# A change to a kernel

A Trainium2 kernel in Tile. Each change is traced through the code before it is run; then its result is given, and at the end why.

## The inputs

From the reference program:

~~~python
D_MODEL = 1024
BATCH = 1
SEQ = 512
DEPTH = 2
DEC_BATCH = 1
DEC_SEQ = 256
PAST_LEN = 128
GRID_W = 64
D_FF = 2816
N_MOD = 9
LRU_W = 384
LRU_BLOCKS = 6
LRU_BS = LRU_W // LRU_BLOCKS
LRU_C = 8.0
CONV_W = 4
RWKV_HEADS = 4
RWKV_HD = 64
RWKV_W = RWKV_HEADS * RWKV_HD
W_LORA = 64
A_LORA = 64
G_LORA = 128
RWKV_IN = 3 * RWKV_W + W_LORA + A_LORA + G_LORA
ATT_HEADS = 6
ATT_KV = 2
ATT_G = ATT_HEADS // ATT_KV
ATT_HD = 64
ATT_Q = ATT_HEADS * ATT_HD
ATT_KVW = ATT_KV * ATT_HD
Q_BLOCK = 128
ROPE_THETA = 10000.0
ROPE_PAIRS = ATT_HD // 4
D_MIX = LRU_W + RWKV_W + ATT_Q
D_IN = 2 * LRU_W + RWKV_IN + ATT_Q + 2 * ATT_KVW
NORM_EPS = 1e-6
GN_EPS = 64e-5
kernel_name = "hybrid_bidir_hymba_encoder"
~~~

The reference program's inputs, by name, type and shape:

~~~text
x_prompt: float32 [1, 512, 1024]
x_sample: float32 [1, 256, 1024]
c_prompt: float32 [1, 1024]
c_sample: float32 [1, 1024]
w_ada: float32 [2, 1024, 9216]
b_ada: float32 [2, 9216]
norm_g: float32 [2, 3, 1024]
ffn_w_in: float32 [2, 2, 1024, 5632]
ffn_w_out: float32 [2, 2, 2816, 1024]
w_mix_in: float32 [2, 1024, 2432]
w_mix_out: float32 [2, 1024, 1024]
lru_conv_w: float32 [2, 4, 384]
lru_conv_b: float32 [2, 384]
lru_w_gate_a: float32 [2, 2, 6, 64, 64]
lru_b_gate_a: float32 [2, 2, 384]
lru_w_gate_x: float32 [2, 2, 6, 64, 64]
lru_b_gate_x: float32 [2, 2, 384]
lru_lambda: float32 [2, 2, 384]
rwkv_mu: float32 [2, 1024]
rwkv_w_up: float32 [2, 2, 64, 256]
rwkv_w0: float32 [2, 2, 256]
rwkv_a_up: float32 [2, 64, 256]
rwkv_a0: float32 [2, 2, 256]
rwkv_g_up: float32 [2, 128, 256]
rwkv_k_k: float32 [2, 256]
rwkv_k_a: float32 [2, 256]
rwkv_r_k: float32 [2, 4, 64]
rwkv_ln_g: float32 [2, 256]
rwkv_ln_b: float32 [2, 256]
attn_q_norm: float32 [2, 64]
attn_k_norm: float32 [2, 64]
~~~

## The kernel

This version passes the check below. Parts that the changes do not touch are left out, as marked.

~~~python
from contextlib import ExitStack
import concourse.bass as bass
import concourse.tile as tile
from concourse import mybir
from concourse._compat import with_exitstack
F32 = mybir.dt.float32
F32R = mybir.dt.float32r
I32 = mybir.dt.int32
AF = mybir.ActivationFunctionType
ALU = mybir.AluOpType
AX = mybir.AxisListType
DM = 1024
KD = 8
SP, SS = 512, 256
T = SP + SS
SEQS = ((0, SP), (SP, SS))
DEPTH = 2
NF = 22
GROUPS = ((0, 6), (6, 6), (12, 5), (17, 5))
NORM_EPS = 1e-6
GN_EPS = 64e-5
EV = (1, 2)
DEC = 0.6065306597126334
SHUF = [i ^ 16 for i in range(32)]
P_BADA, P_NG, P_CW, P_CB, P_BA, P_BX, P_LAM = 0, 72, 96, 108, 111, 117, 123
P_MU, P_W0, P_A0, P_KK, P_KA, P_RK, P_LG, P_LB, P_QN, P_KN = 129, 137, 141, 145, 147, 149, 151, 153, 155, 156
NPRM = 157
C_ID, C_BLK, C_ONE, C_SMF, C_SMB, C_M1F, C_M1B, C_LVF, C_LVB, C_B2 = 0, 128, 256, 384, 512, 640, 672, 704, 832, 960
NCST = 962
NSLOT = (19, 19)
MAGIC = float(0x5F3759DF)
SLACK = 0.6
LOOK = 1
NW = (4, 2)
class Thread:
    def __init__(self, gen, dense, prio):
        self.gen, self.dense, self.prio = gen, dense, prio
        self.ready, self.cond, self.done = 0.0, None, False
class Sched:
    def __init__(self, ratio):
        self.t, self.threads, self.ratio, self.debt = 0.0, [], ratio, 0.0
    def spawn(self, gen, dense=False, prio=0):
        th = Thread(gen, dense, prio)
        th.ready = self.t
        self.threads.append(th)
        return th
    def step(self, th):
        try:
            r = next(th.gen)
        except StopIteration:
            th.done = True
            self.threads.remove(th)
            return
        th.cond = None
        if callable(r):
            th.cond = r
        else:
            th.ready = self.t + r
    def run(self):
        while self.threads:
            act = [th for th in self.threads if th.cond is None or th.cond()]
            assert act, "stuck"
            now = [th for th in act if th.ready <= self.t + 1e-9]
            if not now:
                self.t = min(th.ready for th in act)
                continue
            dn = sorted((th for th in now if th.dense), key=lambda h: (h.prio() if callable(h.prio) else h.prio, h.ready))
            sn = sorted((th for th in now if not th.dense), key=lambda h: (h.prio() if callable(h.prio) else h.prio, h.ready))
            t0 = self.t
            if sn and (self.debt <= SLACK or not dn):
                self.step(sn[0])
                self.debt += (self.t - t0) * self.ratio
            else:
                self.step(dn[0])
                self.debt = max(0.0, self.debt - (self.t - t0))
class Seq:
    def __init__(self, i):
        self.i = i
        self.o, self.n = SEQS[i]
        self.nch = self.n // 64
        self.nt = self.n // 128
@with_exitstack
def trunk_kernel(ctx, tc, xT, cT, wada, wfi, wfo, wmi, wmo, prm, gatew, loraw, cst, rope, scanm, outT, dbg=None):
    nc = tc.nc
    V, A, G, PE = nc.vector, nc.scalar, nc.gpsimd, nc.tensor
    sch = Sched(1.0)
    const = ctx.enter_context(tc.tile_pool(name="const", bufs=1))
    wsp = ctx.enter_context(tc.tile_pool(name="wsp", bufs=NW[0]))
    wraw = ctx.enter_context(tc.tile_pool(name="wraw", bufs=NW[1]))
    adap = ctx.enter_context(tc.tile_pool(name="ada", bufs=2))
    sl = [ctx.enter_context(tc.tile_pool(name=f"slots{i}", bufs=NSLOT[i])) for i in range(2)]
    sm = ctx.enter_context(tc.tile_pool(name="small", bufs=5))
    tiny = ctx.enter_context(tc.tile_pool(name="tiny", bufs=8))
    psd = ctx.enter_context(tc.tile_pool(name="psd", bufs=4, space=bass.MemoryType.PSUM))
    pss = ctx.enter_context(tc.tile_pool(name="pss", bufs=4, space=bass.MemoryType.PSUM))
    dram = ctx.enter_context(tc.tile_pool(name="dram", bufs=1, space=bass.MemoryType.DRAM))
    def slot(q, name, w=None, dt=F32):
        return sl[q.i].tile([128, 2, w or q.n], dt, name=name, tag="s")
    def dbank(n=512, name="db"):
        return psd.tile([128, n], F32, name=name, tag="d")
    def sbank(n=512, name="sb"):
        return pss.tile([128, n], F32, name=name, tag="m")
    def small(w, name="m"):
        t = sm.tile([128, SP + 4], F32, name=name, tag="m")
        return t[:, 0:w]
    def tn(w, name="t"):
        return tiny.tile([128, w], F32, name=name, tag="t")
    def dump(name, q, ap):
        if dbg is not None and name in dbg:
            nc.sync.dma_start(out=dbg[name][:, q.o:q.o + q.n], in_=ap)
    def mm(out, lhsT, rhs, start=True, stop=True):
        PE.matmul(out, lhsT, rhs, start=start, stop=stop, skip_group_check=True)
        k, m, n = lhsT.shape[0], lhsT.shape[-1], rhs.shape[-1]
        if rhs.dtype == F32R:
            sch.t += (n / 2.4 if n >= 256 else 213) * 1e-3
        else:
            conc = 1.0
            if m <= 32:
                conc = 4.0
            elif m <= 64:
                conc = 2.0
            sch.t += max(4 * max(n, m) / 2.4 / conc, 33.0) * 1e-3
    def trp(out, src, idn):
        PE.transpose(out, src, idn)
        sch.t += 0.11
    cs = const.tile([128, NCST], F32, name="cs")
# ... lines 127 to 134 left out
    eye32 = const.tile([128, 32], F32, name="eye32")
    for q in range(4):
        G.tensor_copy(eye32[32 * q:32 * q + 32, :], ident[32 * q:32 * q + 32, 32 * q:32 * q + 32])
    cc = const.tile([128, KD, 2], F32, name="cc")
    nc.sync.dma_start(out=cc, in_=cT)
    sc = const.tile([128, KD, 32], F32, name="sc")
    G.memset(sc, 0.0)
    th_c = const.tile([128, KD, 2], F32, name="th_c")
    A.activation(out=th_c, in_=cc, func=AF.Tanh, scale=0.5)
    V.scalar_tensor_tensor(out=th_c, in0=th_c, scalar=1.0, in1=cc, op0=ALU.add, op1=ALU.mult)
    V.tensor_scalar(sc[:, :, 0:2], th_c, 0.5, None, ALU.mult)
    pr = [const.tile([128, NPRM], F32, name=f"pr{l}") for l in range(DEPTH)]
    nc.sync.dma_start(out=pr[0], in_=prm[0])
    def new_x(q):
        q.xd = [slot(q, f"x{k}") for k in range(4)]
        q.x = [q.xd[k // 2][:, k % 2, :] for k in range(KD)]
    PS, SS_ = Seq(0), Seq(1)
    for q in (PS, SS_):
        new_x(q)
        q.osp = [dram.tile([3, 128, 2, q.n], F32, name=f"osp{q.i}{l}") for l in range(DEPTH)]
        q.xsp = [dram.tile([4, 128, 2, q.n], F32, name=f"xsp{q.i}{l}") for l in range(DEPTH)]
# ... lines 156 to 158 left out
    rp = const.tile([128, 2, SP], F32, name="rp")
    smk = const.tile([128, SP], F32, name="smk")
    gw = const.tile([128, 12, 64], F32, name="gw")
    lw = const.tile([128, 768], F32, name="lw")
    modT = [const.tile([128, 9, KD, 2], F32, name=f"mod{l}") for l in range(DEPTH)]
    scl = [const.tile([128, 3, KD, 2], F32, name=f"scl{l}") for l in range(DEPTH)]
    gat = [const.tile([128, 3, KD, 2], F32, name=f"gat{l}") for l in range(DEPTH)]
    mods_done = set()
    def ada(l, m, lat):
        ps = sbank(256, name="adaps")
        for k in range(KD):
            for jj in range(2):
                u = adap.tile([128, 512], F32, name="adaw", tag="adaw")
                nc.sync.dma_start(out=u, in_=wada[l * 9 + m, k][:, jj * 512:jj * 512 + 512])
                for j in range(2):
                    r = 64 * jj + 32 * j
                    mm(ps[r:r + 32, :], sc[:, k, :], u[:, j * 256:j * 256 + 256], start=(k == 0), stop=(k == KD - 1))
                yield lat
        t = small(256, name="adat")
        V.transpose(out=t, in_=ps)
        V.tensor_tensor(out=modT[l][:, m], in0=t.rearrange("p (a s) -> p a s", s=32)[:, :, 0:2],
                        in1=pr[l][:, P_BADA + m * 8:P_BADA + m * 8 + 8].unsqueeze(2).to_broadcast([128, KD, 2]), op=ALU.add)
        i, w = divmod(m, 3)
        if w == 1:
            V.scalar_tensor_tensor(out=scl[l][:, i], in0=modT[l][:, m], scalar=1.0,
                                   in1=pr[l][:, P_NG + i * 8:P_NG + i * 8 + 8].unsqueeze(2).to_broadcast([128, KD, 2]),
                                   op0=ALU.add, op1=ALU.mult)
        if w == 2:
            V.tensor_scalar(gat[l][:, i], modT[l][:, m], 1.0 if i == 1 else 0.25, None, ALU.mult)
        mods_done.add((l, m))
    def ada_rest():
        for l in range(DEPTH):
            for m in (1, 0, 2, 4, 3, 5, 7, 6, 8):
                if (l, m) not in mods_done:
                    yield from ada(l, m, 2.0)
    def wload(src, n):
        raw = wraw.tile([128, 1024], F32, name="wr", tag="wr")[:, :n]
        nc.sync.dma_start(out=raw, in_=src)
        hi = wsp.tile([128, 1024], F32R, name="wh", tag="wh")
        lo = wsp.tile([128, 1024], F32R, name="wl", tag="wl")
        A.activation(out=hi[:, :n], in_=raw, func=AF.Copy)
        V.tensor_tensor(out=lo[:, :n], in0=raw, in1=hi[:, :n].bitcast(F32), op=ALU.subtract)
        return hi, lo
    def weight_list():
        for l in range(DEPTH):
            for fi in range(2):
                if fi == 1:
                    for mt in range(19):
                        yield wmi[l, mt], 1024
                    for m in range(8):
                        yield wmo[l, m], 1024
                prev = None
                for f0, nf in GROUPS:
                    for p in range(f0, f0 + nf):
                        yield wfi[l, fi, 2 * p], 1024
                        yield wfi[l, fi, 2 * p + 1], 1024
                        if prev is not None:
                            for m in range(8):
                                yield wfo[l, fi, m, :, prev[0] * 128:(prev[0] + prev[1]) * 128], prev[1] * 128
                            prev = None
                    prev = (f0, nf)
                for m in range(8):
                    yield wfo[l, fi, m, :, prev[0] * 128:(prev[0] + prev[1]) * 128], prev[1] * 128
    def wget(q):
        while len(q.wq) < LOOK + 1:
            nx = next(q.wl, None)
            if nx is None:
                break
            q.wq.append(wload(*nx))
        return q.wq.pop(0)
    def mm3(out, w, xs, every):
        wh, wl = w
        nk = len(xs)
        for q, (xh, xl) in enumerate(xs):
            for i, (a, b) in enumerate(((wh, xh), (wh, xl), (wl, xh))):
                mm(out, a[:, q * 128:q * 128 + 128], b, start=(q == 0 and i == 0), stop=(q == nk - 1 and i == 2))
            if q % every == every - 1:
                yield 0.0
    def split(hi, lo, src):
        A.activation(out=hi, in_=src, func=AF.Copy)
        V.tensor_tensor(out=lo, in0=src, in1=hi.bitcast(F32), op=ALU.subtract)
    def rsqrt(out, v, n):
        sh = tiny.tile([128, n], I32, name="sh", tag="t")
        V.tensor_scalar(sh, v.bitcast(I32), 1, None, ALU.logical_shift_right)
        y = tn(n, name="y0")
        V.tensor_scalar(y.bitcast(I32), sh, -1.0, MAGIC, ALU.mult, ALU.add)
        t = tn(n, name="nt")
        for k in range(3):
            V.tensor_tensor(out=t, in0=y, in1=y, op=ALU.mult)
            V.scalar_tensor_tensor(out=t, in0=t, scalar=-0.5, in1=v, op0=ALU.mult, op1=ALU.mult)
            V.scalar_tensor_tensor(out=out if k == 2 else y, in0=t, scalar=1.5, in1=y, op0=ALU.add, op1=ALU.mult)
    def bc_rsqrt(ps, n, mul, add, clamp=None):
        nb = n // 32
        tT = small(n, name="tT")
        V.transpose(out=tT, in_=ps)
# ... lines 254 to 262 left out
        V.transpose(out=rB.rearrange("p (b i) -> p b i", i=32), in_=y.unsqueeze(2).to_broadcast([128, nb, 32]))
        return rB
    def pair(q, name):
        t = slot(q, name, dt=F32R)
        return t[:, 0, :], t[:, 1, :]
    class Norm:
        def __init__(self, q, l, i):
            self.q, self.l, self.i = q, l, i
            self.acc = None
        def add(self, m):
            q = self.q
            if m == 0:
                self.acc = slot(q, "acc")[:, 0, :]
                A.activation(out=self.acc, in_=q.x[0], func=AF.Square)
                return
            s = small(q.n, name="sq")
            A.activation(out=s, in_=q.x[m], func=AF.Square)
            (V if m == 7 else G).tensor_tensor(out=self.acc, in0=self.acc, in1=s, op=ALU.add)
        def finish(self):
            q, l, i = self.q, self.l, self.i
            ps = sbank(q.n, name="ssp")
            mm(ps, ones, self.acc)
            rB = bc_rsqrt(ps, q.n, 1.0 / DM, NORM_EPS)
            self.x = []
            for k in range(KD):
                xh, xl = pair(q, "xn")
                t = small(q.n, name="nx")
                V.tensor_tensor(out=t, in0=q.x[k], in1=rB, op=ALU.mult)
                V.tensor_scalar(t, t, scl[l][:, i, k, q.i:q.i + 1], modT[l][:, 3 * i, k, q.i:q.i + 1], ALU.mult, ALU.add)
                split(xh, xl, t)
                self.x.append((xh, xl))
            return self.x
    def out_proj(q, l, i, xs, nrm, every):
        for m in range(8):
            w = wget(q)
            ps = dbank(q.n, name="ops")
            yield from mm3(ps, w, xs, every)
            V.scalar_tensor_tensor(out=q.x[m], in0=ps, scalar=gat[l][:, i, m, q.i:q.i + 1], in1=q.x[m], op0=ALU.mult, op1=ALU.add)
            if nrm is not None:
                nrm.add(m)
    def ffn(q, l, i, xs, nrm):
        ev = EV[q.i]
        pend = None
        for gi, (f0, nf) in enumerate(GROUPS):
            at = []
            for p in range(f0, f0 + nf):
                wg = wget(q)
                if q.i == 0:
                    pg, pu = dbank(name="pg"), dbank(name="pu")
                else:
                    pb = dbank(name="pb")
                    pg, pu = pb[:, 0:SS], pb[:, SS:2 * SS]
                yield from mm3(pg, wg, xs, ev)
                wu = wget(q)
                yield from mm3(pu, wu, xs, ev)
                s0 = small(q.n, name="sg")
                A.activation(out=s0, in_=pg, func=AF.Tanh, scale=0.5)
                V.scalar_tensor_tensor(out=s0, in0=s0, scalar=1.0, in1=pg, op0=ALU.add, op1=ALU.mult)
                V.tensor_tensor(out=s0, in0=s0, in1=pu, op=ALU.mult)
                ah, al = pair(q, "an")
                split(ah, al, s0)
                at.append((ah, al))
                if pend is not None:
                    yield from pend
                    pend = None
            last = gi == len(GROUPS) - 1
            pend = out_proj(q, l, i, at, nrm if last else None, ev)
        yield from pend
    prm_d = {}
    def prep_params(l):
        p = pr[l]
        d = {}
        d["mu1"] = const.tile([128, 8], F32, name=f"mu1_{l}")
        G.tensor_scalar(d["mu1"], p[:, P_MU:P_MU + 8], -1.0, 1.0, ALU.mult, ALU.add)
        d["muh"] = const.tile([128, 8], F32, name=f"muh_{l}")
        G.tensor_scalar(d["muh"], p[:, P_MU:P_MU + 8], 0.5, None, ALU.mult)
        d["ka1"] = const.tile([128, 2], F32, name=f"ka1_{l}")
        G.tensor_scalar(d["ka1"], p[:, P_KA:P_KA + 2], -0.5, 1.0, ALU.mult, ALU.add)
        d["kah"] = const.tile([128, 2], F32, name=f"kah_{l}")
        G.tensor_scalar(d["kah"], p[:, P_KA:P_KA + 2], 0.5, None, ALU.mult)
        d["bh"] = const.tile([128, 12], F32, name=f"bh_{l}")
        G.tensor_scalar(d["bh"], p[:, P_BA:P_BA + 12], 0.5, None, ALU.mult)
        d["wah"] = const.tile([128, 8], F32, name=f"wah_{l}")
# ... lines 346 to 348 left out
        A.activation(out=ab, in_=lam, func=AF.Abs)
        e = tn(6, name="e")
        A.activation(out=e, in_=ab, func=AF.Exp, scale=-1.0)
        e2 = tn(6, name="e2")
        V.tensor_scalar(e2, e, 2.0, None, ALU.add)
        V.reciprocal(out=e2, in_=e2)
        s = tn(6, name="s_")
        V.tensor_tensor(out=s, in0=e, in1=e2, op=ALU.mult)
        s2 = tn(6, name="s2")
        V.tensor_tensor(out=s2, in0=s, in1=s, op=ALU.mult)
# ... lines 359 to 362 left out
        V.scalar_tensor_tensor(out=u, in0=u, scalar=1.0, in1=s, op0=ALU.add, op1=ALU.mult)
        r = tn(6, name="r_")
        V.tensor_scalar(r, lam, -1.0, 0.0, ALU.mult, ALU.max)
        d["sp8"] = const.tile([128, 6], F32, name=f"sp8_{l}")
        V.scalar_tensor_tensor(out=d["sp8"], in0=u, scalar=2.0, in1=r, op0=ALU.mult, op1=ALU.add)
        V.tensor_scalar(d["sp8"], d["sp8"], 4.0, None, ALU.mult)
        d["sn8"] = const.tile([128, 6], F32, name=f"sn8_{l}")
        V.tensor_scalar(d["sn8"], d["sp8"], -1.0, None, ALU.mult)
        prm_d[l] = d
    def rope_apply(q, src, name):
        n = q.n
        rot = slot(q, "rot")
        V.stream_shuffle(out=rot.rearrange("p a n -> p (a n)"), in_=src.rearrange("p a n -> p (a n)"), mask=SHUF)
        dst = slot(q, name)
        G.tensor_tensor(out=dst, in0=src, in1=rp[:, 0, 0:n].unsqueeze(1).to_broadcast([128, 2, n]), op=ALU.mult)
        V.tensor_tensor(out=rot, in0=rot, in1=rp[:, 1, 0:n].unsqueeze(1).to_broadcast([128, 2, n]), op=ALU.mult)
        V.tensor_tensor(out=dst, in0=dst, in1=rot, op=ALU.add)
        return dst
    def mix_in(q, l, xs, M):
        p, d_, n = pr[l], prm_d[l], q.n
        M.sq, M.qs, M.xc, M.gy, M.f = [], [], [], [], []
        for mt in range(19):
            w = wget(q)
            ps = dbank(n, name="mip")
            yield from mm3(ps, w, xs, EV[q.i])
            if mt < 4:
                if mt % 2 == 0:
                    s, g = slot(q, "sqz"), slot(q, "qg")
                e = mt % 2
                A.activation(out=s[:, e, :], in_=ps, func=AF.Square)
                c = P_QN if mt < 3 else P_KN
                V.tensor_scalar(g[:, e, :], ps, p[:, c:c + 1], None, ALU.mult)
                M.sq.append(s[:, e, :])
                if e == 1:
                    r = rope_apply(q, g, "qr")
                    M.qs += [r[:, 0, :], r[:, 1, :]]
            elif mt == 4:
                M.vf = small(n, name="vf")
                A.activation(out=M.vf, in_=ps, func=AF.Copy)
                M.stage = 1
            elif mt < 8:
                c = mt - 5
                zp = small(n + 3, name="zp")
                G.memset(zp[:, 0:2], 0.0)
                G.memset(zp[:, n + 2:n + 3], 0.0)
                A.activation(out=zp[:, 2:2 + n], in_=ps, func=AF.Copy)
                if c % 2 == 0:
                    xd = slot(q, "xc")
                xc = xd[:, c % 2, :]
                cw = P_CW + c * 4
                V.tensor_scalar(xc, zp[:, 0:n], p[:, cw:cw + 1], p[:, P_CB + c:P_CB + c + 1], ALU.mult, ALU.add)
                for j in range(1, 4):
                    V.scalar_tensor_tensor(out=xc, in0=zp[:, j:j + n], scalar=p[:, cw + j:cw + j + 1], in1=xc,
                                           op0=ALU.mult, op1=ALU.add)
                M.xc.append(xc)
            elif mt < 11:
                c = mt - 8
                if c == 0:
                    gd = [xd, slot(q, "gy")]
                gy = gd[0][:, 1, :] if c == 0 else gd[1][:, c - 1, :]
                yv, y2 = small(n, name="yv"), small(n, name="y2")
                A.activation(out=yv, in_=ps, func=AF.Copy)
                A.activation(out=y2, in_=ps, func=AF.Square)
                V.scalar_tensor_tensor(out=y2, in0=y2, scalar=1.0 / 0.044715, in1=yv, op0=ALU.add, op1=ALU.mult)
                A.activation(out=y2, in_=y2, func=AF.Tanh, scale=0.7978845608028654 * 0.044715)
                V.scalar_tensor_tensor(out=gy, in0=y2, scalar=1.0, in1=yv, op0=ALU.add, op1=ALU.mult)
                M.gy.append(gy)
                M.stage = 2 if mt == 10 else 1
            else:
                i = mt - 11
                zp = small(n + 2, name="zr")
                G.memset(zp[:, 0:1], 0.0)
                G.memset(zp[:, n + 1:n + 2], 0.0)
                if i % 2 == 0:
                    fd = slot(q, "f")
                ft = fd[:, i % 2, :]
                A.activation(out=zp[:, 1:1 + n], in_=ps, func=AF.Copy)
# ... lines 440 to 445 left out
                if i == 7:
                    A.activation(out=ft, in_=ft, func=AF.Tanh, scale=0.5)
                    V.tensor_scalar(ft, ft, 0.5, 0.5, ALU.mult, ALU.add)
                M.f.append(ft)
        M.stage = 3
    def attention(q, l, M):
        n, nt = q.n, q.nt
        yield lambda: M.stage >= 1
        yield 4.0
        rps = sbank(3 * nt * 2, name="rqps")
        for j in range(3):
            for t in range(nt):
                mm(rps[:, (j * nt + t) * 2:(j * nt + t) * 2 + 2], M.sq[j][:, t * 128:t * 128 + 128], blk2)
        rv = tn(6 * nt, name="rv")
        V.tensor_scalar(rv, rps, 1.0 / 64, NORM_EPS, ALU.mult, ALU.add)
        rq = sm.tile([128, 24], F32, name="rq", tag="rq", bufs=2)
        rqv = rq[:, 0:6 * nt]
        rsqrt(rqv, rv, 6 * nt)
        V.tensor_scalar(rqv, rqv, 0.125, None, ALU.mult)
        kr = M.qs[3]
        kp = sbank(n, name="kss")
        mm(kp, blk, M.sq[3])
        rB = bc_rsqrt(kp, n, 1.0 / 64, NORM_EPS)
        V.tensor_tensor(out=kr, in0=kr, in1=rB, op=ALU.mult)
        vp = sbank(n, name="vtp")
        for t in range(nt):
            trp(vp[:, t * 128:t * 128 + 128], M.vf[:, t * 128:t * 128 + 128], ident)
        M.od = [slot(q, "oa"), slot(q, "oa")]
        M.oa = [M.od[0][:, 0, :], M.od[0][:, 1, :], M.od[1][:, 0, :]]
        vt = M.od[1][:, 1, :]
        A.activation(out=vt, in_=vp, func=AF.Copy)
        M.sq = M.vf = None
        yield 4.0
        units = [(j, qt, hh) for j in range(3) for qt in range(nt) for hh in range(2)]
        st = {}
        def stA(u):
            j, qt, hh = units[u]
            b0, c0 = 64 * hh, qt * 128
            S = sbank(n, name="S")
            mm(S, M.qs[j][b0:b0 + 64, c0:c0 + 128], kr[b0:b0 + 64, :])
            mx = tn(1, name="mx")
            V.tensor_reduce(out=mx, in_=S, axis=AX.X, op=ALU.max)
# ... lines 488 to 491 left out
            ssum = tn(1, name="ssum")
            A.activation(out=Pm, in_=S, func=AF.Exp, bias=nb, scale=rq[:, c:c + 1], accum_out=ssum)
            ri = tn(1, name="ri")
            V.reciprocal(out=ri, in_=ssum)
            V.tensor_scalar(Pm, Pm, ri, None, ALU.mult)
            st[u] = Pm
        def stB(u):
            Pm = st[u]
            ptp = sbank(n, name="ptp")
            for kt in range(nt):
                trp(ptp[:, kt * 128:kt * 128 + 128], Pm[:, kt * 128:kt * 128 + 128], ident)
            PT = small(n, name="PT")
            A.activation(out=PT, in_=ptp, func=AF.Copy)
            st[u] = PT
        def stC(u):
            j, qt, hh = units[u]
            b0, c0 = 64 * hh, qt * 128
            if hh == 0:
                st["o"] = sbank(128, name="avp")
            o = st["o"]
            PT = st.pop(u)
            for kt in range(nt):
                mm(o[b0:b0 + 64, :], vt[:, kt * 128 + b0:kt * 128 + b0 + 64], PT[:, kt * 128:kt * 128 + 128],
                   start=(kt == 0), stop=(kt == nt - 1))
            if hh == 1:
                A.activation(out=M.oa[j][:, c0:c0 + 128], in_=o, func=AF.Copy)
# ... lines 518 to 526 left out
    def lru(q, l, M):
        p, d_, n = pr[l], prm_d[l], q.n
        yield lambda: M.stage >= 2
        yield 3.0
        M.ol = []
        for c in range(3):
            xc = M.xc[c]
            th_r, th_i = slot(q, "gr"), slot(q, "gi")
            for d in range(2):
                for t, g in enumerate((th_r, th_i)):
                    ps = sbank(n, name="gps")
                    for b in (0, 64):
                        mm(ps[b:b + 64, :], gw[b:b + 64, (d * 2 + t) * 3 + c, :], xc[b:b + 64, :])
                    bc = t * 6 + d * 3 + c
                    A.activation(out=g[:, d, :], in_=ps, func=AF.Tanh, bias=d_["bh"][:, bc:bc + 1], scale=0.5)
                yield 0.0
            a = slot(q, "a")
            V.scalar_tensor_tensor(out=th_i, in0=th_i, scalar=1.0, in1=xc.unsqueeze(1).to_broadcast([128, 2, n]),
                                   op0=ALU.add, op1=ALU.mult)
            for d in range(2):
                kn, kp = (d_[z][:, d * 3 + c:d * 3 + c + 1] for z in ("sn8", "sp8"))
                A.activation(out=a[:, d, :], in_=th_r[:, d, :], func=AF.Exp, bias=kn, scale=kn)
                A.activation(out=th_r[:, d, :], in_=th_r[:, d, :], func=AF.Tanh, bias=kp, scale=kp)
            for d in range(2):
                a2 = small(n, name="a2")
                G.tensor_tensor(out=a2, in0=a[:, d, :], in1=a[:, d, :], op=ALU.mult)
                V.scalar_tensor_tensor(out=th_r[:, d, :], in0=a2, scalar=1.0, in1=th_r[:, d, :], op0=ALU.add, op1=ALU.mult)
            A.activation(out=th_r, in_=th_r, func=AF.Sqrt, scale=0.25)
            V.tensor_tensor(out=th_i, in0=th_r, in1=th_i, op=ALU.mult)
            V.tensor_tensor_scan(out=th_r[:, 0, :], data0=a[:, 0, :], data1=th_i[:, 0, :], initial=0.0, op0=ALU.mult, op1=ALU.add)
            V.tensor_tensor_scan(out=th_r[:, 1, ::-1], data0=a[:, 1, ::-1], data1=th_i[:, 1, ::-1], initial=0.0,
                                 op0=ALU.mult, op1=ALU.add)
            if c % 2 == 0:
                od = slot(q, "ol")
                M.old = getattr(M, "old", []) + [od]
            o = od[:, c % 2, :]
            G.tensor_tensor(out=o, in0=th_r[:, 0, :], in1=th_r[:, 1, :], op=ALU.add)
            V.scalar_tensor_tensor(out=o, in0=o, scalar=0.5, in1=M.gy[c], op0=ALU.mult, op1=ALU.mult)
            M.ol.append(o)
            yield 5.0
    def c3(ap):
        return ap.rearrange("p (c t) -> p c t", t=64)
    def ch(t, c):
        return t[:, c * 64:c * 64 + 64]
    def tr64(out, src, b):
        mm(out, src, ident[b:b + 64, b:b + 64])
    def rwkv_pair(q, l, hp, M):
        p, n, nch = pr[l], q.n, q.nch
# ... lines 575 to 577 left out
        NC2 = 2 * nch
        kb = slot(q, "kb")
        kk, bon = kb[:, 0, :], kb[:, 1, :]
        V.tensor_scalar(kk, k, p[:, P_KK + hp:P_KK + hp + 1], None, ALU.mult)
        ksq = small(n, name="ksq")
        A.activation(out=ksq, in_=kk, func=AF.Square)
        V.scalar_tensor_tensor(out=bon, in0=r, scalar=p[:, P_RK + hp:P_RK + hp + 1], in1=k, op0=ALU.mult, op1=ALU.mult)
        cs_, at_ = slot(q, "csum"), slot(q, "aa")
        for d in range(2):
            q4 = d * 2 + hp
            up = sbank(n, name="up")
            mm(up, lw[0:64, d * 256 + hp * 128:d * 256 + hp * 128 + 128], wa[0:64, :])
            A.activation(out=cs_[:, d, :], in_=up, func=AF.Tanh, bias=d_["wah"][:, q4:q4 + 1], scale=0.5)
        ap = sbank(n, name="ap")
# ... lines 592 to 597 left out
        V.tensor_tensor_scan(out=cu[:, 0, :], data0=smk[:, 0:n], data1=cs_[:, 0, :], initial=0.0, op0=ALU.mult, op1=ALU.add)
        V.tensor_tensor_scan(out=cu[:, 1, ::-1], data0=smk[:, 0:n], data1=cs_[:, 1, ::-1], initial=0.0, op0=ALU.mult, op1=ALU.add)
        Pt = sl[q.i].tile([128, 2, nch, 65], F32, name="Pt", tag="s")
        G.memset(Pt[:, 0, :, 0:1], 1.0)
        G.memset(Pt[:, 1, :, 64:65], 1.0)
        A.activation(out=Pt[:, 0, :, 1:65], in_=c3(cu[:, 0, :]), func=AF.Exp, scale=-0.5 * DEC)
        A.activation(out=Pt[:, 1, :, 0:64], in_=c3(cu[:, 1, :]), func=AF.Exp, scale=-0.5 * DEC)
        A.activation(out=cu, in_=cu, func=AF.Exp, scale=0.5 * DEC)
        yield 2.0
        kp = sbank(n, name="kkp")
        mm(kp, blk, ksq)
        rB = bc_rsqrt(kp, n, None, None, clamp=1e-24)
        V.tensor_tensor(out=kk, in0=kk, in1=rB, op=ALU.mult)
        bp = sbank(n, name="bp")
        mm(bp, blk, bon)
        V.tensor_tensor(out=bon, in0=v, in1=bp, op=ALU.mult)
        PC = sm.tile([128, 2, nch], F32, name="PC", tag="PC", bufs=2)
        G.tensor_copy(PC[:, 0, :], Pt[:, 0, :, 64])
        G.tensor_copy(PC[:, 1, :], Pt[:, 1, :, 0])
        At, Rt, Bt, Kt = (slot(q, z) for z in ("At", "Rt", "Bt", "Kt"))
        for d in range(2):
            i1, pv = ((1, 0), (0, 1))[d]
            V.scalar_tensor_tensor(out=c3(At[:, d, :]), in0=c3(kk), scalar=-1.0, in1=Pt[:, d, :, pv:pv + 64], op0=ALU.mult, op1=ALU.mult)
            G.tensor_tensor(out=c3(Rt[:, d, :]), in0=c3(r), in1=Pt[:, d, :, i1:i1 + 64], op=ALU.mult)
        V.scalar_tensor_tensor(out=Bt, in0=at_, scalar=1.0, in1=kk.unsqueeze(1).to_broadcast([128, 2, n]), op0=ALU.add, op1=ALU.mult)
        V.scalar_tensor_tensor(out=Bt, in0=Bt, scalar=0.5, in1=cu, op0=ALU.mult, op1=ALU.mult)
        V.tensor_scalar(at_, at_, d_["kah"][:, hp:hp + 1], d_["ka1"][:, hp:hp + 1], ALU.mult, ALU.add)
        G.tensor_tensor(out=at_, in0=at_, in1=k.unsqueeze(1).to_broadcast([128, 2, n]), op=ALU.mult)
        V.tensor_tensor(out=Kt, in0=at_, in1=cu, op=ALU.mult)
        yield 10.0 if q.i == 0 else 7.0
        def fl(t):
            return t.rearrange("p a n -> p (a n)")
        Af, Rf, Bf, Kf = fl(At), fl(Rt), fl(Bt), fl(Kt)
        nbk = 1 if 2 * n <= 512 else 2
        gpb = NC2 // nbk
        wb = gpb * 64
        def dsplit(t, e):
            return fl(t)[:, e * wb:e * wb + wb]
        SC = [[None, None], [None, None]]
        for h in range(2):
            b, nb = 64 * h, 64 - 64 * h
            for i, t in enumerate((Af, Rf)):
                z = slot(q, "SC")
                for e in range(nbk):
                    ps = sbank(wb, name="scps")
                    for c in range(gpb):
                        g = e * gpb + c
                        mm(ch(ps, c)[b:b + 64], ch(Bf, g)[b:b + 64], ch(t, g)[b:b + 64])
                        mm(ch(ps, c)[nb:nb + 64], ch(Kf, g)[b:b + 64], ch(t, g)[b:b + 64])
                    for d in range(2) if nbk == 1 else (e,):
                        o = d * n - e * wb
                        V.tensor_tensor(out=c3(z[:, d, :]), in0=c3(ps[:, o:o + n]),
# ... lines 650 to 652 left out
        BT, SAV = [], []
# ... lines 654 to 665 left out
        ps = sbank(n, name="vtps")
# ... lines 667 to 676 left out
        def blks():
            for h in range(2):
                for b in range(2):
                    z = 64 * h + 32 * b
                    yield h, b, slice(z, z + 32), slice(32 * b, 32 * b + 32)
        def mtile(name):
            return sm.tile([128, NC2, 32], F32, name=name, tag=f"xi{q.i}", bufs=4)
        def t32(ps):
            return ps.rearrange("p (c t) -> p c t", t=32)
        def flat(x):
            return x.rearrange("p c t -> p (c t)")
        XT, X, Y = mtile("XT"), mtile("X"), mtile("Y")
# ... lines 689 to 693 left out
        V.transpose(out=flat(X), in_=flat(XT))
# ... lines 695 to 715 left out
        ps = sbank(NC2 * 32, name="yps")
# ... lines 717 to 732 left out
        ps = sbank(NC2 * 32, name="dps")
# ... lines 734 to 748 left out
        for i in range(nch):
            gs = (i, NC2 - 1 - i)
            sel = slice(i, NC2 - i, NC2 - 1 - 2 * i)
            if i > 0:
# ... lines 753 to 756 left out
                zt = sm.tile([128, 2, 64], F32, name="zt", tag="zt", bufs=3)
# ... lines 758 to 773 left out
            if i > 0:
                spt = sm.tile([128, 2, 64], F32, name="spt", tag="spt", bufs=3)
# ... lines 776 to 805 left out
        V.tensor_reduce(out=st, in_=c3(yp), axis=AX.X, op=ALU.add)
        V.tensor_scalar(st, st, 1.0 / 64, None, ALU.mult)
        V.tensor_tensor(out=y3, in0=c3(yp), in1=st.unsqueeze(2).to_broadcast([128, nch, 64]), op=ALU.subtract)
        ys = small(n, name="ys")
        A.activation(out=ys, in_=yt, func=AF.Square)
        va = tn(nch, name="va")
        V.tensor_reduce(out=va, in_=c3(ys), axis=AX.X, op=ALU.add)
# ... lines 813 to 815 left out
        V.tensor_tensor(out=y3, in0=y3, in1=rs.unsqueeze(2).to_broadcast([128, nch, 64]), op=ALU.mult)
# ... lines 817 to 822 left out
        A.activation(out=yf, in_=yp, func=AF.Identity, bias=p[:, P_LB + hp:P_LB + hp + 1], scale=p[:, P_LG + hp:P_LG + hp + 1])
# ... lines 824 to 826 left out
        V.tensor_tensor(out=yf, in0=yf, in1=gp, op=ALU.mult)
# ... lines 828 to 831 left out
    def chainp(*gs):
        for g in gs:
            yield from g
    def layer_thread(q, th):
        P0 = q.i == 0
        def prio(v):
            th[q.i].prio = v
# ... lines 839 to 843 left out
        for m in range(KD):
            nrm.add(m)
        xs = nrm.finish()
        yield 0.0
        for l in range(DEPTH):
            n2 = Norm(q, l, 1)
            prio(1 if P0 else 2)
            yield from ffn(q, l, 0, xs, n2)
            if P0:
                pst[0] = l
            if l not in prm_d:
                prep_params(l)
                nc.sync.dma_start(out=gw, in_=gatew[l])
                nc.sync.dma_start(out=lw, in_=loraw[l])
                if l == 0:
                    nc.sync.dma_start(out=rp, in_=rope)
                    nc.sync.dma_start(out=smk, in_=scanm)
            yield lambda: (l, 3) in mods_done and (l, 4) in mods_done
            prio(0)
            yield 1.5
            xs = n2.finish()
            for k in range(4):
                nc.sync.dma_start(out=q.xsp[l][k], in_=q.xd[k])
            q.x = q.xd = None
            yield 6.0
            M = Mix()
            M.stage, M.orw = 0, []
            tl = [sch.spawn(attention(q, l, M)), sch.spawn(lru(q, l, M))]
            yield from mix_in(q, l, xs, M)
            xs = None
            n2.x = None
            yield lambda: all(t.done for t in tl)
            dump(f"att{l}", q, M.oa[0])
            dump(f"lru{l}", q, M.ol[0])
            nc.sync.dma_start(out=q.osp[l][0], in_=M.old[0])
            nc.sync.dma_start(out=q.osp[l][1][:, 0, :], in_=M.old[1][:, 0, :])
            nc.sync.dma_start(out=q.osp[l][1][:, 1, :], in_=M.oa[0])
            nc.sync.dma_start(out=q.osp[l][2][:, 0, :], in_=M.oa[1])
            nc.sync.dma_start(out=q.osp[l][2][:, 1, :], in_=M.oa[2])
            M.ol = M.oa = M.od = M.old = None
            def pairs():
                for hp in range(2):
                    yield from rwkv_pair(q, l, hp, M)
            tr = [sch.spawn(pairs())]
            yield lambda: all(t.done for t in tr)
            dump(f"rwkv{l}", q, M.orw[0])
            yield lambda: (l, 5) in mods_done
            yield 3.0
            new_x(q)
            for k in range(4):
                nc.sync.dma_start(out=q.xd[k], in_=q.xsp[l][k])
            xo = []
            od = []
            for k in range(3):
                od.append(slot(q, "ol"))
                nc.sync.dma_start(out=od[k], in_=q.osp[l][k])
            for t in [od[k // 2][:, k % 2, :] for k in range(6)] + M.orw:
                xh, xl = pair(q, "xo")
                split(xh, xl, t)
                xo.append((xh, xl))
            M = None
            n3 = Norm(q, l, 2)
            yield from out_proj(q, l, 1, xo, n3, EV[q.i])
            yield lambda: (l, 6) in mods_done and (l, 7) in mods_done
            yield 1.5
            xs = n3.finish()
            for k in range(KD):
                dump(f"xm{l}{k}", q, q.x[k])
            yield 6.0
            n1 = Norm(q, l + 1, 0) if l + 1 < DEPTH else None
            prio(3 if P0 else (lambda l=l: 2 if pst[0] > l else 4))
            yield lambda: (l, 8) in mods_done
            yield from ffn(q, l, 2, xs, n1)
            if n1 is not None:
                yield lambda: (l + 1, 0) in mods_done and (l + 1, 1) in mods_done
                prio(1 if P0 else 2)
                yield 1.5
                xs = n1.finish()
                yield 6.0
        for k in range(KD):
            nc.sync.dma_start(out=outT[k][:, q.o:q.o + q.n], in_=q.x[k])
    with tc.manual_schedule(engines={mybir.EngineType.PE}):
        for g in (ada(0, 1, 0.0), ada(0, 0, 0.0)):
            for _ in g:
                pass
        for q in (PS, SS_):
            q.wl, q.wq = weight_list(), []
        th = {}
        th[0] = sch.spawn(layer_thread(PS, th), dense=True, prio=1)
        th[1] = sch.spawn(layer_thread(SS_, th), dense=True, prio=2)
        sch.spawn(ada_rest(), prio=-1)
        sch.run()
# ... lines 936 to 952 left out
        same = r // (2 * b) == q // (2 * b)
# ... lines 954 to 971 left out
def _layout(i):
    import numpy as np
    f = {k: np.asarray(v) for k, v in i.items()}
    L = DEPTH
# ... lines 976 to 989 left out
    wmo = f["w_mix_out"][:, rows].reshape(L, KD, 128, 8, 128).transpose(0, 3, 2, 1, 4).reshape(L, 8, 128, 1024)
    def cm(a):
        return a.reshape(a.shape[0], -1, 128).transpose(0, 2, 1)
    pr = np.concatenate([
# ... lines 994 to 998 left out
        np.tile(f["attn_q_norm"], (1, 2))[:, :, None], np.tile(f["attn_k_norm"], (1, 2))[:, :, None],
# ... lines 1000 to 1014 left out
_ORDER = ["xT", "cT", "wada", "wfi", "wfo", "wmi", "wmo", "prm", "gatew", "loraw", "cst", "rope", "scanm"]
def kernel(**inputs):
# ... lines 1017 to 1024 left out
    for name in _ORDER:
        a = lay[name]
        arrays[f"in_{name}_dram"] = a
        args.append(nc.dram_tensor(f"in_{name}_dram", a.shape, _mybir.dt.from_np(a.dtype), kind="ExternalInput").ap())
    args.append(nc.dram_tensor("out_0_dram", (KD, 128, T), F32, kind="ExternalOutput").ap())
# ... lines 1030 to 1035 left out
~~~

## The check

Each version is built for the chip and then run in the instruction-level simulator with its race detector on. The run must end, and the outputs must be finite and agree with the reference within bounds. A version can fail by a data race, a semaphore race, a deadlock, NaN or inf, wrong values, a read of memory that it has not written, or a refusal by the build. The simulator fills memory that was never written with NaN and refuses most reads of bytes that still belong to an earlier tile. Tile gives a tile its slot at its first write; tiles of one tag take their slots in the order in which the code first writes them, while other ready work may be reordered; a deadlock over slots is found when the kernel is built.

## Change 1, to the kernel above

~~~diff
--- before.py
+++ after.py
@@ -30,8 +30,14 @@
 NSLOT = (19, 19)
 MAGIC = float(0x5F3759DF)
 SLACK = 0.6
-LOOK = 1
-NW = (4, 2)
+LOOK = 2
+LF = 1.0
+LA = 0.0
+L_ACC = (6.0, 4.0)
+L_NRM = (12.0, 7.0)
+L_PREP = (12.0, 8.0)
+NW = 8
+NR = 4
 class Thread:
     def __init__(self, gen, dense, prio):
         self.gen, self.dense, self.prio = gen, dense, prio
@@ -55,7 +61,7 @@
         if callable(r):
             th.cond = r
         else:
-            th.ready = self.t + r
+            th.ready = self.t + (r * LF + LA if r > 0 else 0.0)
     def run(self):
         while self.threads:
             act = [th for th in self.threads if th.cond is None or th.cond()]
@@ -85,8 +91,7 @@
     V, A, G, PE = nc.vector, nc.scalar, nc.gpsimd, nc.tensor
     sch = Sched(1.0)
     const = ctx.enter_context(tc.tile_pool(name="const", bufs=1))
-    wsp = ctx.enter_context(tc.tile_pool(name="wsp", bufs=NW[0]))
-    wraw = ctx.enter_context(tc.tile_pool(name="wraw", bufs=NW[1]))
+    wsp = ctx.enter_context(tc.tile_pool(name="wsp", bufs=NW))
     adap = ctx.enter_context(tc.tile_pool(name="ada", bufs=2))
     sl = [ctx.enter_context(tc.tile_pool(name=f"slots{i}", bufs=NSLOT[i])) for i in range(2)]
     sm = ctx.enter_context(tc.tile_pool(name="small", bufs=5))
@@ -164,11 +169,15 @@
     scl = [const.tile([128, 3, KD, 2], F32, name=f"scl{l}") for l in range(DEPTH)]
     gat = [const.tile([128, 3, KD, 2], F32, name=f"gat{l}") for l in range(DEPTH)]
     mods_done = set()
-    def ada(l, m, lat):
+    def ada_tile():
+        return adap.tile([128, 512], F32, name="adaw", tag="adaw")
+    def ada_head():
+        return slot(SS_, "adaw").rearrange("p a n -> p (a n)")
+    def ada(l, m, lat, alloc=ada_tile):
         ps = sbank(256, name="adaps")
         for k in range(KD):
             for jj in range(2):
-                u = adap.tile([128, 512], F32, name="adaw", tag="adaw")
+                u = alloc()
                 nc.sync.dma_start(out=u, in_=wada[l * 9 + m, k][:, jj * 512:jj * 512 + 512])
                 for j in range(2):
                     r = 64 * jj + 32 * j
@@ -191,34 +200,40 @@
             for m in (1, 0, 2, 4, 3, 5, 7, 6, 8):
                 if (l, m) not in mods_done:
                     yield from ada(l, m, 2.0)
+    def wtile(dt, name):
+        return wsp.tile([128, 512], dt, name=name, tag=name)
     def wload(src, n):
-        raw = wraw.tile([128, 1024], F32, name="wr", tag="wr")[:, :n]
+        raw = wsp.tile([128, 512], F32, name="wr", tag="wr", bufs=NR)[:, :n]
         nc.sync.dma_start(out=raw, in_=src)
-        hi = wsp.tile([128, 1024], F32R, name="wh", tag="wh")
-        lo = wsp.tile([128, 1024], F32R, name="wl", tag="wl")
+        hi, lo = wtile(F32R, "wh"), wtile(F32R, "wl")
         A.activation(out=hi[:, :n], in_=raw, func=AF.Copy)
         V.tensor_tensor(out=lo[:, :n], in0=raw, in1=hi[:, :n].bitcast(F32), op=ALU.subtract)
         return hi, lo
-    def weight_list():
+    def weight_units():
         for l in range(DEPTH):
             for fi in range(2):
                 if fi == 1:
                     for mt in range(19):
-                        yield wmi[l, mt], 1024
+                        yield wmi[l, mt]
                     for m in range(8):
-                        yield wmo[l, m], 1024
+                        yield wmo[l, m]
                 prev = None
                 for f0, nf in GROUPS:
                     for p in range(f0, f0 + nf):
-                        yield wfi[l, fi, 2 * p], 1024
-                        yield wfi[l, fi, 2 * p + 1], 1024
+                        yield wfi[l, fi, 2 * p]
+                        yield wfi[l, fi, 2 * p + 1]
                         if prev is not None:
                             for m in range(8):
-                                yield wfo[l, fi, m, :, prev[0] * 128:(prev[0] + prev[1]) * 128], prev[1] * 128
+                                yield wfo[l, fi, m, :, prev[0] * 128:(prev[0] + prev[1]) * 128]
                             prev = None
                     prev = (f0, nf)
                 for m in range(8):
-                    yield wfo[l, fi, m, :, prev[0] * 128:(prev[0] + prev[1]) * 128], prev[1] * 128
+                    yield wfo[l, fi, m, :, prev[0] * 128:(prev[0] + prev[1]) * 128]
+    def weight_list():
+        for u in weight_units():
+            n = u.shape[-1]
+            for c in range(0, n, 512):
+                yield u[:, c:min(c + 512, n)], min(512, n - c)
     def wget(q):
         while len(q.wq) < LOOK + 1:
             nx = next(q.wl, None)
@@ -226,13 +241,15 @@
                 break
             q.wq.append(wload(*nx))
         return q.wq.pop(0)
-    def mm3(out, w, xs, every):
-        wh, wl = w
+    def mm3(out, q, xs, every):
         nk = len(xs)
-        for q, (xh, xl) in enumerate(xs):
+        for k, (xh, xl) in enumerate(xs):
+            if k % 4 == 0:
+                wh, wl = wget(q)
+            c = (k % 4) * 128
             for i, (a, b) in enumerate(((wh, xh), (wh, xl), (wl, xh))):
-                mm(out, a[:, q * 128:q * 128 + 128], b, start=(q == 0 and i == 0), stop=(q == nk - 1 and i == 2))
-            if q % every == every - 1:
+                mm(out, a[:, c:c + 128], b, start=(k == 0 and i == 0), stop=(k == nk - 1 and i == 2))
+            if k % every == every - 1:
                 yield 0.0
     def split(hi, lo, src):
         A.activation(out=hi, in_=src, func=AF.Copy)
@@ -288,15 +305,14 @@
                 xh, xl = pair(q, "xn")
                 t = small(q.n, name="nx")
                 V.tensor_tensor(out=t, in0=q.x[k], in1=rB, op=ALU.mult)
-                V.tensor_scalar(t, t, scl[l][:, i, k, q.i:q.i + 1], modT[l][:, 3 * i, k, q.i:q.i + 1], ALU.mult, ALU.add)
+                A.activation(out=t, in_=t, func=AF.Identity, bias=modT[l][:, 3 * i, k, q.i:q.i + 1], scale=scl[l][:, i, k, q.i:q.i + 1])
                 split(xh, xl, t)
                 self.x.append((xh, xl))
             return self.x
     def out_proj(q, l, i, xs, nrm, every):
         for m in range(8):
-            w = wget(q)
             ps = dbank(q.n, name="ops")
-            yield from mm3(ps, w, xs, every)
+            yield from mm3(ps, q, xs, every)
             V.scalar_tensor_tensor(out=q.x[m], in0=ps, scalar=gat[l][:, i, m, q.i:q.i + 1], in1=q.x[m], op0=ALU.mult, op1=ALU.add)
             if nrm is not None:
                 nrm.add(m)
@@ -306,15 +322,13 @@
         for gi, (f0, nf) in enumerate(GROUPS):
             at = []
             for p in range(f0, f0 + nf):
-                wg = wget(q)
                 if q.i == 0:
                     pg, pu = dbank(name="pg"), dbank(name="pu")
                 else:
                     pb = dbank(name="pb")
                     pg, pu = pb[:, 0:SS], pb[:, SS:2 * SS]
-                yield from mm3(pg, wg, xs, ev)
-                wu = wget(q)
-                yield from mm3(pu, wu, xs, ev)
+                yield from mm3(pg, q, xs, ev)
+                yield from mm3(pu, q, xs, ev)
                 s0 = small(q.n, name="sg")
                 A.activation(out=s0, in_=pg, func=AF.Tanh, scale=0.5)
                 V.scalar_tensor_tensor(out=s0, in0=s0, scalar=1.0, in1=pg, op0=ALU.add, op1=ALU.mult)
@@ -380,11 +394,10 @@
         return dst
     def mix_in(q, l, xs, M):
         p, d_, n = pr[l], prm_d[l], q.n
-        M.sq, M.qs, M.xc, M.gy, M.f = [], [], [], [], []
+        M.sq, M.qs, M.xc, M.gy, M.f, M.old = [], [], [], [], [], []
         for mt in range(19):
-            w = wget(q)
             ps = dbank(n, name="mip")
-            yield from mm3(ps, w, xs, EV[q.i])
+            yield from mm3(ps, q, xs, EV[q.i])
             if mt < 4:
                 if mt % 2 == 0:
                     s, g = slot(q, "sqz"), slot(q, "qg")
@@ -408,6 +421,7 @@
                 A.activation(out=zp[:, 2:2 + n], in_=ps, func=AF.Copy)
                 if c % 2 == 0:
                     xd = slot(q, "xc")
+                    M.old.append(xd)
                 xc = xd[:, c % 2, :]
                 cw = P_CW + c * 4
                 V.tensor_scalar(xc, zp[:, 0:n], p[:, cw:cw + 1], p[:, P_CB + c:P_CB + c + 1], ALU.mult, ALU.add)
@@ -430,6 +444,8 @@
                 M.stage = 2 if mt == 10 else 1
             else:
                 i = mt - 11
+                if i == 4:
+                    yield lambda: M.lru_done
                 zp = small(n + 2, name="zr")
                 G.memset(zp[:, 0:1], 0.0)
                 G.memset(zp[:, n + 1:n + 2], 0.0)
@@ -470,9 +486,8 @@
         vp = sbank(n, name="vtp")
         for t in range(nt):
             trp(vp[:, t * 128:t * 128 + 128], M.vf[:, t * 128:t * 128 + 128], ident)
-        M.od = [slot(q, "oa"), slot(q, "oa")]
-        M.oa = [M.od[0][:, 0, :], M.od[0][:, 1, :], M.od[1][:, 0, :]]
-        vt = M.od[1][:, 1, :]
+        M.oa = M.qs[0:3]
+        vt = M.sq[0]
         A.activation(out=vt, in_=vp, func=AF.Copy)
         M.sq = M.vf = None
         yield 4.0
@@ -556,14 +571,12 @@
             V.tensor_tensor_scan(out=th_r[:, 0, :], data0=a[:, 0, :], data1=th_i[:, 0, :], initial=0.0, op0=ALU.mult, op1=ALU.add)
             V.tensor_tensor_scan(out=th_r[:, 1, ::-1], data0=a[:, 1, ::-1], data1=th_i[:, 1, ::-1], initial=0.0,
                                  op0=ALU.mult, op1=ALU.add)
-            if c % 2 == 0:
-                od = slot(q, "ol")
-                M.old = getattr(M, "old", []) + [od]
-            o = od[:, c % 2, :]
+            o = xc
             G.tensor_tensor(out=o, in0=th_r[:, 0, :], in1=th_r[:, 1, :], op=ALU.add)
             V.scalar_tensor_tensor(out=o, in0=o, scalar=0.5, in1=M.gy[c], op0=ALU.mult, op1=ALU.mult)
             M.ol.append(o)
             yield 5.0
+        M.lru_done = True
     def c3(ap):
         return ap.rearrange("p (c t) -> p c t", t=64)
     def ch(t, c):
@@ -624,7 +637,7 @@
         V.tensor_scalar(at_, at_, d_["kah"][:, hp:hp + 1], d_["ka1"][:, hp:hp + 1], ALU.mult, ALU.add)
         G.tensor_tensor(out=at_, in0=at_, in1=k.unsqueeze(1).to_broadcast([128, 2, n]), op=ALU.mult)
         V.tensor_tensor(out=Kt, in0=at_, in1=cu, op=ALU.mult)
-        yield 10.0 if q.i == 0 else 7.0
+        yield L_PREP[q.i]
         def fl(t):
             return t.rearrange("p a n -> p (a n)")
         Af, Rf, Bf, Kf = fl(At), fl(Rt), fl(Bt), fl(Kt)
@@ -860,14 +873,14 @@
                     nc.sync.dma_start(out=smk, in_=scanm)
             yield lambda: (l, 3) in mods_done and (l, 4) in mods_done
             prio(0)
-            yield 1.5
+            yield L_ACC[q.i]
             xs = n2.finish()
             for k in range(4):
                 nc.sync.dma_start(out=q.xsp[l][k], in_=q.xd[k])
             q.x = q.xd = None
-            yield 6.0
+            yield L_NRM[q.i]
             M = Mix()
-            M.stage, M.orw = 0, []
+            M.stage, M.orw, M.lru_done = 0, [], False
             tl = [sch.spawn(attention(q, l, M)), sch.spawn(lru(q, l, M))]
             yield from mix_in(q, l, xs, M)
             xs = None
@@ -880,7 +893,7 @@
             nc.sync.dma_start(out=q.osp[l][1][:, 1, :], in_=M.oa[0])
             nc.sync.dma_start(out=q.osp[l][2][:, 0, :], in_=M.oa[1])
             nc.sync.dma_start(out=q.osp[l][2][:, 1, :], in_=M.oa[2])
-            M.ol = M.oa = M.od = M.old = None
+            M.ol = M.oa = M.old = M.qs = M.gy = M.xc = None
             def pairs():
                 for hp in range(2):
                     yield from rwkv_pair(q, l, hp, M)
@@ -905,11 +918,11 @@
             n3 = Norm(q, l, 2)
             yield from out_proj(q, l, 1, xo, n3, EV[q.i])
             yield lambda: (l, 6) in mods_done and (l, 7) in mods_done
-            yield 1.5
+            yield L_ACC[q.i]
             xs = n3.finish()
             for k in range(KD):
                 dump(f"xm{l}{k}", q, q.x[k])
-            yield 6.0
+            yield L_NRM[q.i]
             n1 = Norm(q, l + 1, 0) if l + 1 < DEPTH else None
             prio(3 if P0 else (lambda l=l: 2 if pst[0] > l else 4))
             yield lambda: (l, 8) in mods_done
@@ -917,13 +930,13 @@
             if n1 is not None:
                 yield lambda: (l + 1, 0) in mods_done and (l + 1, 1) in mods_done
                 prio(1 if P0 else 2)
-                yield 1.5
+                yield L_ACC[q.i]
                 xs = n1.finish()
-                yield 6.0
+                yield L_NRM[q.i]
         for k in range(KD):
             nc.sync.dma_start(out=outT[k][:, q.o:q.o + q.n], in_=q.x[k])
     with tc.manual_schedule(engines={mybir.EngineType.PE}):
-        for g in (ada(0, 1, 0.0), ada(0, 0, 0.0)):
+        for g in (ada(0, 1, 0.0, ada_head), ada(0, 0, 0.0, ada_head)):
             for _ in g:
                 pass
         for q in (PS, SS_):
~~~

### Trace

1. The diff, hunk by hunk.
- Constants: LOOK 1 to 2, `NW = 8`, `NR = 4`, delays `L_ACC`, `L_NRM`, `L_PREP`.
- `Sched.step`: ready time becomes `r * LF + LA` for positive r.
- Pools: `wraw` goes; `wsp` holds tags `wh`, `wl`, `wr`.
- `ada`: allocator argument; `ada_head` takes tag `s` slots of SS_.
- `wload`, `weight_units`, `weight_list`: chunks of at most 512 columns.
- `mm3`: takes `q`, calls `wget` at k = 0 and 4. `out_proj`, `ffn`, `mix_in` drop their own `wget`.
- `Norm.finish`: scale and shift move to ScalarE.
- `mix_in`: `M.old` filled there, and a wait on `M.lru_done` at i == 4.
- `attention`: `M.oa = M.qs[0:3]`, `vt = M.sq[0]`.
- `lru`: `o = xc`, then `M.lru_done = True`.
- `layer_thread`: delays, `lru_done` set to False, more names cleared. Prologue `ada` uses `ada_head`.

2. `Sched.step`. LF is 1.0 and LA is 0.0, so 4.0 gives 4.0 and 0.0 gives 0.0. Only the changed delay constants alter the PE trace order.

3. Weight space. Before: `wh` and `wl` 4 x 4096 each, `wr` 2 x 4096, together 40960 bytes per partition. After: 8 x 2048 twice plus 4 x 2048, again 40960. No growth.

4. Do weight chunks meet the right k? A 1024-wide unit gives chunks 0:512 and 512:1024. `mm3` with nk = 8 calls `wget` at k = 0 and 4, and `c = (k % 4) * 128` runs 0, 128, 256, 384 twice. A group of 6 gives 768 columns: 512 and 256, used by k = 0..3 and k = 4, 5 (c = 0, 128). A group of 5 gives 640: 512 and 128, k = 4 reads c = 0. Each call draws two chunks and each unit supplies two, so the stream cannot slip. Unit order is wfi 2p, 2p+1, then the pending wfo, which matches `ffn`, where `pend` is a lazy generator that runs after `pu`. The mixer's out projection has 6 + 2 = 8 inputs, if `M.orw` holds two as before. `start` stays at k = 0, i = 0 and `stop` at the last product.

5. Can `wh` run out? After a `wget` a sequence holds 2 queued chunks and 1 in use; the next `wget` comes after the in-use chunk's last matmul has been traced, and adds one. That makes 3 still needed per sequence, 6 for both, under 8. `wr` is read only by the activation and the subtract of its own load, neither of which needs a later matmul; 4 slots suffice. The `[:, :n]` reads of `hi`, `raw` and `lo` cover exactly what was written, and matmuls stay below n.

6. PSUM under the interleaving. For SS_, `pg` and `pu` share one bank; `pu` starts after `pg`'s group has ended, and the Trainium skill's page "PSUM — Partial Sum Buffer" says `first_mm` clears bits and not data, so `pg` stays intact. Weight fetches inside a group touch no PSUM.

7. `ada_head`. The slot is [128, 2, 256], flattened to 512 columns, equal to the old [128, 512]. Two calls make 32 tiles, against 19 slots, so the slots rotate. Each tile's readers are the two matmuls traced right after its DMA, so PE order always reaches them. The reads `u[:, j * 256:j * 256 + 256]` stay within 512.

8. `Norm.finish`. Identity with `bias` = modT and `scale` = scl computes t * scl + modT, the same formula; both are [128, 1] F32 in SBUF. The Trainium skill's page "ScalarE: Activation LUTs" gives `func(scale * in + bias)` with per-partition pointer operands. `split` follows through `t`, ordered by Tile's tracking.

9. `vt = M.sq[0]`. Is a square still needed when vt overwrites it? The `rps` matmuls read `M.sq[0..2]` and `mm(kp, blk, M.sq[3])` reads the last, all traced before `A.activation(out=vt, in_=vp, ...)`. Tile orders that write behind the matmul reads. vt has n columns, and `stC` reads up to (nt-1)*128 + 128 = n. `M.sq` is filled only for mt < 4, before stage 1, so setting it to None harms nothing.

10. `M.oa[j]` is `M.qs[j]`. `stC` at hh == 1 writes columns c0:c0+128, all 128 partitions. `stA` reads those columns for (j, qt, 0) and (j, qt, 1) only. First unit pair: columns 0:128 of qs[0] are read by units 0 and 1, written by stC(1), which needs st[1] from stA(1). Middle: unit 9 at j = 1, qt = 0 for nt = 4 is alike. Last: units 22 and 23, columns 384:512 of qs[2]. A later unit reads other columns or another j. `kr` is qs[3], outside 0:3, though it shares a tile with qs[2]; its half is untouched. The driving loop is left out, yet stC(u) consumes the result of stA(u), which forces this order.

11. `o = xc` in `lru`. For c = 0, readers of xc are the eight gate matmuls and the `th_i` product; both precede the GpSimd write. `M.gy[0]` lives in half 1 of the second `xc` tile and `M.xc[2]` in half 0, so the c = 0 write to the first tile and the c = 2 write to half 0 miss it. `M.old` receives tiles at c = 0 and c = 2: `osp[0]` gets ol0 and ol1, `osp[1][:, 0]` gets ol2. This agrees with the reload order, followed by oa0, oa1, oa2. The stores wait for both threads to be done.

12. Tag `s` count in the mixer, 19 slots. Live: xn 8, the first `sqz` 1 (vt), `qr` 2, `xc` 2, `gy` 1, `f` at most 2 before the wait: 16. `lru` adds `gr`, `gi`, `a`: 19, exactly the limit. Does the second `sqz` add one? Its readers are the attention prefix matmuls, traced after stage 1 and 4 units of delay, while `lru` needs stage 2, six tiles of mix work later, plus 3.0. `qg` and `rot` are released without later matmuls. Each next c reuses the three temporaries after the previous c's scans and sum. After `lru_done`, `gy` and the temporaries go and `f` reaches 4: 8+1+2+2+4 = 17. `Pm`'s allocation is left out and cannot be counted.

13. Can the wait on `M.lru_done` hang the trace? It is reached at mt = 15; stage became 2 at mt = 10, so `lru` is runnable on time alone. The `mip` bank held meanwhile is from `psd`, which `lru` does not use, and the other sequence needs at most 2 of the 3 others. `lru_done` is set False before the threads spawn.

14. Tag `m` of `small`, 5 buffers. Longer delays shift which threads overlap; attention keeps `Pm` and `PT` across steps, and `zp`, `yv`, `y2` are short-lived. The code adds no new long-lived holder, but the interleaving cannot be fully replayed with attention's loop left out. This remains a possible deadlock without evidence for it.

15. Weighing. Aliasing in steps 9 to 11 closes by trace order and weight chunks match. The riskiest access is `lru`'s third temporary at exactly 19 slots, closed by `yield lambda: M.lru_done`, which caps `f` at two. A slot deadlock is the leading alternative; the forecast is a pass.

Verdict before the run: it passes the check (chance of passing: 77 in 100).

### Result

The version passed the check.

## Why change 1 passed

A near version deadlocked:

~~~text
DeadlockException: Deadlock detected!
Tile wr_22247 (needed by I-22248, InstDMACopy from kernel.py::200) is waiting for a slot of tag 'wr' (without tag= or offset=, a tile's tag is its name) of pool 'wsp' (bufs=4); all of that tag's slots are held by wr_22034, wr_22076, wr_22135, wr_22195.
Tile f_22027 (needed by I-22029, InstTensorScalarPtr from kernel.py::446) is waiting for a slot of tag 's' of pool 'slots0' (bufs=19); all of that tag's slots are held by f_21827, gi_22012, gr_22011, gy_21537, oa_21294, oa_21295, ol_21918, qr_21068, qr_21154, xc_21301, xc_21447, xn_20828, xn_20834, xn_20840, xn_20846, xn_20852, xn_20858, xn_20864, xn_20870.
[cut]
~~~

From that version to this one (the hunks that bear on the fault; 8 others are left out):

~~~diff
--- before.py
+++ after.py
@@ -437,4 +445,6 @@
             else:
                 i = mt - 11
+                if i == 4:
+                    yield lambda: M.lru_done
                 zp = small(n + 2, name="zr")
                 G.memset(zp[:, 0:1], 0.0)
@@ -477,7 +487,6 @@
         for t in range(nt):
             trp(vp[:, t * 128:t * 128 + 128], M.vf[:, t * 128:t * 128 + 128], ident)
-        M.od = [slot(q, "oa"), slot(q, "oa")]
-        M.oa = [M.od[0][:, 0, :], M.od[0][:, 1, :], M.od[1][:, 0, :]]
-        vt = M.od[1][:, 1, :]
+        M.oa = M.qs[0:3]
+        vt = M.sq[0]
         A.activation(out=vt, in_=vp, func=AF.Copy)
         M.sq = M.vf = None
@@ -563,12 +572,10 @@
             V.tensor_tensor_scan(out=th_r[:, 1, ::-1], data0=a[:, 1, ::-1], data1=th_i[:, 1, ::-1], initial=0.0,
                                  op0=ALU.mult, op1=ALU.add)
-            if c % 2 == 0:
-                od = slot(q, "ol")
-                M.old = getattr(M, "old", []) + [od]
-            o = od[:, c % 2, :]
+            o = xc
             G.tensor_tensor(out=o, in0=th_r[:, 0, :], in1=th_r[:, 1, :], op=ALU.add)
             V.scalar_tensor_tensor(out=o, in0=o, scalar=0.5, in1=M.gy[c], op0=ALU.mult, op1=ALU.mult)
             M.ol.append(o)
             yield 5.0
+        M.lru_done = True
     def c3(ap):
         return ap.rearrange("p (c t) -> p c t", t=64)
@@ -867,12 +874,12 @@
             yield lambda: (l, 3) in mods_done and (l, 4) in mods_done
             prio(0)
-            yield 1.5
+            yield L_ACC[q.i]
             xs = n2.finish()
             for k in range(4):
                 nc.sync.dma_start(out=q.xsp[l][k], in_=q.xd[k])
             q.x = q.xd = None
-            yield 6.0
+            yield L_NRM[q.i]
             M = Mix()
-            M.stage, M.orw = 0, []
+            M.stage, M.orw, M.lru_done = 0, [], False
             tl = [sch.spawn(attention(q, l, M)), sch.spawn(lru(q, l, M))]
             yield from mix_in(q, l, xs, M)
@@ -924,11 +931,11 @@
                 yield lambda: (l + 1, 0) in mods_done and (l + 1, 1) in mods_done
                 prio(1 if P0 else 2)
-                yield 1.5
+                yield L_ACC[q.i]
                 xs = n1.finish()
-                yield 6.0
+                yield L_NRM[q.i]
         for k in range(KD):
             nc.sync.dma_start(out=outT[k][:, q.o:q.o + q.n], in_=q.x[k])
-    with tc.manual_schedule(engines={mybir.EngineType.PE, mybir.EngineType.DVE, mybir.EngineType.Activation, mybir.EngineType.Pool}):
-        for g in (ada(0, 1, 0.0), ada(0, 0, 0.0)):
+    with tc.manual_schedule(engines={mybir.EngineType.PE}):
+        for g in (ada(0, 1, 0.0, ada_head), ada(0, 0, 0.0, ada_head)):
             for _ in g:
                 pass
~~~

The tight place here is tag `s` of pool `slots0`, with 19 slots, while `mix_in` and `lru` overlap. At the second `f` tile the count is 8 xn, 1 `sqz` (now `vt`), 2 `qr`, 2 `xc`, 1 `gy` and 2 `f`, which is 16. `gr`, `gi` and `a` bring it to 19.

The near version's message lists 8 xn, 2 `qr`, 2 `xc`, `gy`, 1 `f`, `gr`, `gi`, 2 `oa` and 1 `ol`. That is 19, with `f_22027` waiting. With that `f` and `a` its demand was 21. `M.oa = M.qs[0:3]` with `vt = M.sq[0]` replaces two `oa` tiles by one `sqz`. `o = xc` removes `ol`. That gives 19.

`yield lambda: M.lru_done` at `i == 4` then keeps the third and fourth `f` out until `gr`, `gi`, `a` and `gy` are finished with.

The rule is from the task's statement of Tile: tiles of one tag are first written in code order, so an `a` written after a stuck `f` cannot overtake it. The waiting `wr` is likely a consequence.

The engine set of `manual_schedule` and the delays also differ, and no run separates them. The kernel before the change also has separate `oa` and `ol` tiles. It differs from the near version in engine set and in where `wr` is allocated (`wraw`, against pool `wsp` with `bufs=4` in the message). Other differences are not all printed, and what protected it is not run.

On a chip. No chip run of this version is shown, and a pass in the simulator leaves that open.

The trace in hindsight. The forecast was right. Step 12 decided it: its 16, 19 and 17 recount correctly, and the near message's holder list agrees with the same kinds of tile. Steps 9 to 11 supply the aliasing that makes the count fit.

Step 15 credits the wait that "caps `f` at two", which is true, but the near version stopped with one `f` held and the next waiting. The tiles saved by steps 9 to 11 matter there as much. Step 2 has one false sentence: the delay constants are not all that alters the PE trace order, since `yield lambda: M.lru_done` can also hold `mix_in` back, as step 15 itself relies on. 

Step 10 rests partly on attention's left-out loop. Step 12 leaves `Pm` uncounted, and step 14 is an open guess about tag `m`. The pass settles all three for the build and simulator only.

To carry over. When a change aliases outputs onto existing tiles in a pool that runs full, count the live tiles of the tag at each allocation where two generators overlap. Then check that the readers of all overwritten columns come earlier, and that any added wait sits before the allocation that would exceed the pool.
